# A change to a kernel

A Trainium2 kernel in raw Bass. Each change is traced through the code before it is run; then its result is given, and at the end why.

## The inputs

From the reference program:

~~~python
D_MODEL = 2048
BATCH = 1
SEQ = 256
DEPTH = 1
N_META = 16
CONV_CH = D_MODEL
CONV_WIDTH = 31
GLA_HEADS = 4
GLA_DK = D_MODEL // 2 // GLA_HEADS
GLA_DV = D_MODEL // GLA_HEADS
GLA_GATE_RANK = 16
GLA_TAU = 16.0
GLA_CHUNK = 64
PEER_HEADS = 8
PEER_NKEYS = 128
PEER_N = PEER_NKEYS * PEER_NKEYS
PEER_DK = 256
PEER_TOPK = 16
PEER_TOKEN_BLOCK = 128
EPS = 1e-6
COL_CONV = 2 * CONV_CH
COL_Q = GLA_HEADS * GLA_DK
COL_K = GLA_HEADS * GLA_DK
COL_V = GLA_HEADS * GLA_DV
COL_R = GLA_HEADS * GLA_DV
COL_A = GLA_GATE_RANK
COL_MERGE = 2 * D_MODEL
COL_TOTAL = COL_CONV + COL_Q + COL_K + COL_V + COL_R + COL_A + COL_MERGE
N_MEM = 256
N_MIXERS = 2
EXPAND = 2
INNER = EXPAND * D_MODEL
XA_HEADS = 4
XA_WIDTH = INNER // 4
XA_DIM = XA_WIDTH // XA_HEADS
MIX_WIDTH = INNER - XA_WIDTH
DN_HEAD_DIM = 128
DN_V_HEADS = MIX_WIDTH // DN_HEAD_DIM
DN_QK_HEADS = DN_V_HEADS // 2
DN_QK_WIDTH = DN_QK_HEADS * DN_HEAD_DIM
DN_CONV = 4
DN_CHUNK = 64
SB_HEAD_DIM = 128
SB_BLOCK = 128
def setup_inputs(seed=0):
    out = dict(first_inputs(seed))
    for name, value in second_inputs(seed + 1).items():
        if name != "x":
            out[name + "_2"] = value
    return out
def setup_inputs(seed=0):
    import zlib
    import numpy as np
    out = dict(_drawn_inputs(seed))
    spreads = {}
    factors = {'conv_ln_g': 2.966,
     'conv_ln_b': 3.087,
     'gla_norm_g': 3.449,
     'norm_g_2': 3.802,
     'mem_norm_g_2': 8.0,
     'xa_q_norm_g_2': 8.0,
     'xa_k_norm_g_2': 8.0,
     'dn_out_norm_g_2': 6.136}
    for name, (base, spread) in spreads.items():
        noise = np.random.default_rng([zlib.crc32(name.encode()), seed]).standard_normal(out[name].shape)
        drawn = base * np.exp(spread * noise) if base else spread * noise
        out[name] = __import__('jax').numpy.asarray(drawn.astype(out[name].dtype))
    for name, factor in factors.items():
        out[name] = (out[name] * factor).astype(out[name].dtype)
    return out
~~~

## The kernel

This version passes the check below. Parts that the changes do not touch are left out, as marked.

~~~python
import itertools
import math
from contextlib import ExitStack, contextmanager
import concourse.bass as bass
from concourse import mybir
F32 = mybir.dt.float32
U32 = mybir.dt.uint32
ALU = mybir.AluOpType
ACT = mybir.ActivationFunctionType
AX = mybir.AxisListType
ds = bass.ds
P = 128
D = 2048
# ... lines 14 to 17 left out
MT = TX // P
# ... lines 19 to 37 left out
GSUB = 16
PH, NKEY, PTOP = 8, 128, 16
CD = 1280
DH = 128
# ... lines 42 to 63 left out
def build(nc, a, out):
# ... lines 65 to 84 left out
    with outer:
# ... lines 86 to 91 left out
        iota = tensor("iota", [P, NKEY])
# ... lines 93 to 98 left out
        mem = tensor("mem", [P, MEM])
# ... lines 100 to 108 left out
        def load_panels(sp, source, turns, g0, first=1):
# ... lines 110 to 126 left out
        NT, NSUB = 2 * GH, GC // GSUB
        FS = 5
        first = [x for j in range(KT) for x in (("a", j), ("b", j))]
# ... lines 130 to 142 left out
        rT, bT, S = spot(16896, KT, TX), spot(20992, NT, T), spot(23168, NT, GDV)
# ... lines 144 to 169 left out
        with phase() as c:
# ... lines 171 to 183 left out
            with nc.Block() as block:
# ... lines 185 to 427 left out
                def _(act):
                    at = [2 * KT]
                    def evict_to(upto):
                        for n in range(at[0], upto):
# ... lines 432 to 435 left out
                            if kind in "kq":
                                nc.scalar.activation(kq[:, t if kind == "k" else NT + t, :], src[:, 0:T], ACT.Copy).then_inc(kq_out, 1)
                            elif kind == "v":
                                nc.scalar.activation(vm[:, t, :], src[:, 0:NM], ACT.Copy).then_inc(v_out, 1)
                                nc.scalar.activation(vT[:, t, :], src[:, NM:T], ACT.Copy).then_inc(v_out, 1)
# ... lines 441 to 454 left out
                    def fade(x, src, by):
                        nc.scalar.activation(x, src, ACT.Exp, scale=1.0 / GTAU).then_inc(by, 1)
                    def kt_evict(n, L):
                        act.wait_ge(kt_done, n + 1)
                        nc.scalar.activation(kdt[0:L, :, :], PS[0:L, 0:2, :].rearrange("p b (t n) -> p (b t) n", n=P),
                                             ACT.Copy).then_inc(kt_out, 1)
                    def vt_evict(n, L):
                        act.wait_ge(vt_done, n + 1)
                        nc.scalar.activation(vt[0:L, :, :], PS[0:L, 0:4, :], ACT.Copy).then_inc(vt_out, 1)
                    def o_norm(n):
# ... lines 465 to 470 left out
                        nc.scalar.activation(rsn[:, 0, :], ssn, ACT.Sqrt, bias=eps_c[:, :], scale=1.0 / GDV).then_inc(o_roots, 1)
                    def o_evict(n):
                        act.wait_ge(o_inv, n + 1)
                        for h in range(GH):
                            nc.scalar.activation(o_tok[:, h, :], PS[:, h, :], ACT.Copy, scale=rsn[:, 1, h:h + 1]).then_inc(o_out, 1)
# ... lines 476 to 482 left out
                    for m, rows in enumerate((P, P, NM)):
                        nc.scalar.activation(ss[0:rows, 1, m:m + 1], ss[0:rows, 0, m:m + 1], ACT.Sqrt,
                                             bias=eps_c[0:rows, :], scale=1.0 / D).then_inc(rt_done, 1)
                    act.wait_ge(par_in, 16)
                    for k in range(1, KT, 2):
                        act.wait_ge(tr, k + 1)
                        nc.scalar.activation(xT[:, k, :], PS[:, norm_bank(k), 0:T], ACT.Copy,
                                             scale=pcol("norm1_g", k)).then_inc(ev_act, 1)
# ... lines 491 to 496 left out
                    nc.scalar.activation(alT, PS[0:GRANK, 0, 0:T], ACT.Copy).then_inc(al_out, 1)
                    for half in range(2):
                        evict_to(34 + 2 * half)
                        tb, col, _ = PAR["b_alpha"]
                        for t in range(4 * half, 4 * half + 4):
                            act.wait_ge(z_ready, t + 1)
                            nc.scalar.activation(bT[:, t, :], PS[:, t % 4, 0:T], ACT.Identity,
                                                 bias=par[:, tb, col + t:col + t + 1]).then_inc(z_out, 1)
                    act.wait_ge(z_out, NT)
                    nc.scalar.activation(ls, bT, ACT.Abs).then_inc(lg, 1)
                    act.wait_ge(lg, 1)
                    nc.scalar.activation(ls, ls, ACT.Exp, scale=-1.0).then_inc(lg, 1)
                    act.wait_ge(lg, 2)
                    nc.scalar.activation(ls, ls, ACT.Ln, bias=1.0).then_inc(lg, 1)
# ... lines 511 to 524 left out
                    nc.scalar.activation(rstd, PS[:, 1, 0:TX], ACT.Sqrt, bias=eps_c[:, :], scale=1.0 / D).then_inc(root, 1)
                    evict_to(54)
                    act.wait_ge(normed, 1)
                    for k in range(KT):
                        nc.scalar.activation(conv_y[:, k, :], conv_y[:, k, :], ACT.Silu, bias=pcol("conv_ln_b", k),
                                             scale=pcol("conv_ln_g", k)).then_inc(conv_act, 1)
# ... lines 531 to 557 left out
                def _(dve):
# ... lines 559 to 582 left out
                    def chunk_diffs(n):
# ... lines 584 to 589 left out
                        for sub in range(NSUB):
# ... lines 591 to 596 left out
                            ins = nc.vector.tensor_tensor(qs[:, :, sub * GSUB:w], b[:, :, sub * GSUB:w],
                                                          r.broadcast_to([P, NT, GSUB]), ALU.subtract)
                        ins.then_inc(diffs, 1)
                    def ks_mul(n, half):
                        k0 = NM + n * GC
                        for sub in range(NSUB):
                            w = (sub + 1) * GSUB
                            x = ks(half, sub)
                            ins = nc.vector.tensor_tensor(x, x, kq[:, NT // 2 * half:NT // 2 * (half + 1), k0:k0 + w], ALU.mult)
                        ins.then_inc(muls, 1)
# ... lines 607 to 626 left out
                    def state(n, half):
                        dve.wait_ge(s_done, 2 * n + half + 1)
                        for t in range(4 * half, 4 * half + 4):
                            if n == 0:
                                ins = nc.vector.tensor_copy(S[:, t, :], PS[:, t % 4, :])
                            else:
                                ins = nc.vector.scalar_tensor_tensor(S[:, t, :], S[:, t, :], dec[:, t, :], PS[:, t % 4, :],
                                                                     ALU.mult, ALU.add)
                        ins.then_inc(s_out, 1)
# ... lines 636 to 644 left out
                    nc.vector.tensor_tensor_reduce(out=S[:, 0:4, :].rearrange("p t n -> p (t n)"), in0=xtok[:, 1, :], in1=xtok[:, 1, :],
                                                   scale=1.0, scalar=0.0, op0=ALU.mult, op1=ALU.add,
# ... lines 647 to 665 left out
                    done = 0
                    tb, col, _ = PAR["conv_b"]
                    for g in range(KT // 2):
                        dve.wait_ge(glu, 2 * g + 2)
                        for tap in range(CONV_W):
                            for j in (2 * g, 2 * g + 1):
                                src = hp[:, j % 4, tap:tap + TX]
                                w = cw[:, tap * KT + j:tap * KT + j + 1]
                                if tap == 0:
                                    ins = nc.vector.tensor_scalar(acc[:, j % 4, :], src, w, par[:, tb, col + j:col + j + 1],
                                                                  ALU.mult, ALU.add)
                                else:
                                    dve.wait_ge(taps_done, done - 1)
                                    dst = acc[:, j % 4, :] if tap < CONV_W - 1 else conv_y[:, j, :]
                                    ins = nc.vector.scalar_tensor_tensor(dst, src, w, acc[:, j % 4, :], ALU.mult, ALU.add)
                                ins.then_inc(taps_done, 1)
# ... lines 682 to 699 left out
                    nc.vector.tensor_tensor(conv_y, conv_y, mu.unsqueeze(1).broadcast_to([P, KT, TX]), ALU.subtract).then_inc(centred, 1)
# ... lines 701 to 712 left out
                    nc.vector.tensor_tensor(conv_y, conv_y, rstd.unsqueeze(1).broadcast_to([P, KT, TX]), ALU.mult).then_inc(normed, 1)
# ... lines 714 to 739 left out
        HN, US, GS, VS, OS = MT * PH, 4, 4, 4, 4
# ... lines 741 to 745 left out
        W1 = spot(4096, NKEY, P)
        weights_of = (W0, W1)
        Ug = spot(12544, US, D)
        mem_tok, kraw, grow = spot(16640, MT, D), spot(20736, 2 * PH, P), spot(33536, D)
        keyT, memT = spot(31488, 2 * PH, P), spot(27392, KT, TX)
        scores = (spot(33536, PH, 2 * NKEY), spot(25344, PH, 2 * NKEY))
        q2T = spot(22272, 2, 2, TX)
        first, second = spot(22272, OS, NKEY), spot(22272 + OS * NKEY, OS, NKEY)
        Vg = spot(23296, GS, CG)
        Vd = spot(23296 + GS * CG, VS, CD)
        assert 23296 + GS * CG + VS * CD <= 31488
# ... lines 757 to 763 left out
        keys, wall, turned = piece(MT, 2, P), piece(MT, P), piece(3, P)
        ex, den, rden = piece(HN, PTOP), piece(HN), piece(HN)
        dots, gel, negmax = piece(2, PTOP), piece(PTOP), piece(HN)
        assert _o[0] <= 22272
        _o[0] = 23296
        sw2, cand, cand2 = piece(2, NKEY), piece(PTOP * PTOP), piece(PTOP * PTOP)
        val, idxf, posf, best = piece(2, PTOP), piece(2, PTOP), piece(2, PTOP), piece(HN, PTOP)
        hot, ssp, ssm = piece(2, PTOP, PTOP), piece(MT, 8), piece(2, MT)
        rs2, ssf = piece(2, MT), piece(6, MT)
        assert _o[0] <= 25344
        LOWEST = -3.0e38
        LINKS = 20
        WS = 5
        wts = ring[:, :, :, :].rearrange("p s k n -> p (s k n)")[:, 0:WS * KT * P].rearrange("p (s k n) -> p s k n", k=KT, n=P)
        wt_in = [sem(f"wt_in{s}") for s in range(WS)]
        ab_in = sem("wab_in")
# ... lines 780 to 797 stand in the diff
            vg_in = [sem(f"vg_in{s}") for s in range(GS)]
            vd_in = [sem(f"vd_in{s}") for s in range(VS)]
            with nc.Block() as block:
                @block.sync
                def _(sp):
                    for m in range(MT):
                        sp.dma_start(mem_tok[:, m, :], a["mem_2"][0, m * P:(m + 1) * P, :]).then_inc(m_in, 16)
                    load_panels(sp, wout_panel, 2, G_WO)
                    load_panels(sp, wq_panel, 2, G_WQ, 0)
                    load_turn(sp, kvk_panel, 0, G_KK)
                    load_turn(sp, kvv_panel, 0, G_KV)
                    sp.wait_ge(found, HN)
                    sp.wait_ge(tile_ready, KV_END)
                    for i in range(NKEY):
                        if i >= VS:
                            sp.wait_ge(vd_used, i - VS + 1)
                        sp.dma_start(Vd[:, i % VS, :], a["peer_vd"][i * P:(i + 1) * P, :]).then_inc(vd_in[i % VS], 16)
                        if i == 80:
                            sp.wait_ge(vd_used, 32)
                            sp.dma_start(frow, a["normf_g"].unsqueeze(0).broadcast_to([P, D])).then_inc(f_in, 16)
                            sp.dma_start(wab, a["dn_ab"]).then_inc(ab_in, 16)
                    for s in range(WS):
                        sp.wait_ge(vd_used, min(16 * (s + 1), NKEY - 1))
                        sp.dma_start(wts[:, s, :, :], a["dn_tiles"][48 + s]).then_inc(wt_in[s], 16)
                @block.gpsimd
                def _(pool):
                    for m in range(MT):
                        nc.gpsimd.dma_start(h_tok[:, m, :], a["x"][0, m * P:(m + 1) * P, :]).then_inc(x_in, 16)
                    for n, name in enumerate(("peer_k1", "peer_k2")):
                        nc.gpsimd.dma_start(kraw[:, n * PH:(n + 1) * PH, :],
                                            a[name][0].rearrange("h n d -> n h d")).then_inc(k_in, 16)
                    nc.gpsimd.dma_start(grow, a["norm2_g"][0:1, :].broadcast_to([P, D])).then_inc(g_in, 16)
                    for n in range(HN):
                        pool.wait_ge(found, n + 1)
                        for j in range(PTOP):
                            at = n * PTOP + j
                            if at >= US:
                                pool.wait_ge(u_used, at - US + 1)
                                pool.sem_inc(pool_step, 1)
                            nc.gpsimd.indirect_dma_start(
                                Ug[:, at % US, :], None, a["peer_u"][0],
                                bass.IndirectOffsetOnAxis(ap=idx[:, n, j:j + 1], axis=0)).then_inc(u_in[at % US], 16)
                    pool.wait_ge(exp_ready, HN)
# ... lines 841 to 846 stand in the diff
                            nc.gpsimd.indirect_dma_start(
                                Vg[:, at % GS, :], None, a["peer_vg"],
                                bass.IndirectOffsetOnAxis(ap=idx[:, n, j:j + 1], axis=0)).then_inc(vg_in[at % GS], 16)
                    pool.wait_ge(x_in, 32)
                    pool.wait_ge(k_in, 32)
                    pool.wait_ge(g_in, 16)
                @block.tensor
                def _(pe):
                    def h_transposes(p):
                        pe.wait_ge(h_added, 2 * p + 2)
                        if p == 0:
                            pe.wait_ge(kt_out, 1)
                        elif p >= 2:
# ... lines 860 to 865 left out
                    def mem_transposes(n):
# ... lines 867 to 869 left out
                        elif n >= 2:
# ... lines 871 to 876 left out
                    for p in range(2 * RING):
# ... lines 878 to 887 left out
                        if p == 0:
                            pe.wait_ge(k_in, 32)
                            for n in range(2 * PH):
# ... lines 891 to 898 left out
                    def score_products(h):
# ... lines 900 to 903 left out
                        elif h >= 2:
                            pe.wait_ge(sc_out, 2 * h - 2)
                        for m in range(MT):
                            for side in range(2):
# ... lines 908 to 911 left out
                    for h in range(PH):
                        s = h % RING
                        pe.wait_ge(slot_loaded[s], 16 * (G_WQ // RING + 1 + h // RING))
                        for side in range(2):
# ... lines 916 to 920 left out
                            for k in range(KT):
# ... lines 922 to 926 left out
                                last = nc.tensor.matmul(PS[:, n % 4, 0:TX], ring[:, s, k, side * P:(side + 1) * P], xnT[:, k, :],
                                                        start=(k == 0), stop=(k == KT - 1))
                            last.then_inc(tile_ready, 1)
                            if h and side == 0:
                                score_products(h - 1)
                    score_products(PH - 1)
                    pe.wait_ge(mt_out, KT)
                    for s in range(RING):
                        pe.wait_ge(slot_loaded[s], 16 * (G_KK // RING + 1))
                        for h in range(TPP):
                            t = s * TPP + h
                            if t < 4:
                                pe.wait_ge(q_out, 2 * PH - 3 + t)
                            else:
                                pe.wait_ge(kk_taken, t - 3)
# ... lines 942 to 945 left out
                    for s in range(RING):
                        pe.wait_ge(slot_loaded[s], 16 * (G_KV // RING + 1))
                        for m in range(MT):
                            t = s * MT + m
                            if t < 4:
                                pe.wait_ge(kk_taken, TPI - 3 + t)
                            else:
                                pe.wait_ge(kv_taken, t - 3)
# ... lines 954 to 957 left out
                    def pick_transposes(m):
                        pe.wait_ge(found, PH * (m + 1))
                        if m == 0:
                            pe.wait_ge(sc_out, 2 * PH)
                        else:
                            pe.wait_ge(it_out, m)
                        for side in range(2):
                            nc.tensor.transpose(PS[:, 5, side * P:(side + 1) * P], keys[:, m, side, :], ident[:, :])
                        pe.wait_ge(w_ready, PH * (m + 1))
                        nc.tensor.transpose(PS[:, 5, 2 * P:3 * P], wall[:, m, :], ident[:, :]).then_inc(it_done, 1)
                    def dense(i, m):
                        pe.wait_ge(vd_in[i % VS], 16 * (i // VS + 1))
                        if i == 0:
                            pe.wait_ge(w_out, NKEY // 4 * (m + 1))
                            if m == 0:
                                pe.wait_ge(kv_taken, TPI)
                                pe.wait_ge(sc_out, 2 * PH)
                        for at in range(0, CD, BANK):
                            w = min(BANK, CD - at)
                            to = PS[:, 2 * m + at // BANK, :] if w == BANK else PS[:, 4 + m, 0:w]
                            last = nc.tensor.matmul(to, weights_of[m][:, i, :], Vd[:, i % VS, at:at + w],
                                                    start=(i == 0), stop=(i == NKEY - 1))
                        return last
                    for m in range(MT):
                        pick_transposes(m)
                        for t in range(P):
# ... lines 984 to 990 stand in the diff
                            if m and t % 32 == 31:
                                dense(t // 32, 0)
                    for i in range(NKEY):
                        if i >= VS:
                            dense(i, 0)
                        last = dense(i, 1)
                        if i < NKEY - 1:
                            last.then_inc(vd_used, 1)
                        else:
                            last.then_inc(y_dense, 1)
# ... lines 1001 to 1010 left out
                def _(act):
                    def h_evict(p):
                        act.wait_ge(ht_done, p + 1)
                        for k in range(2):
                            nc.scalar.activation(xnT[:, 2 * p + k, :], PS[:, 4 + p % 2, k * TX:(k + 1) * TX], ACT.Copy,
                                                 scale=pcol("norm2_g", 2 * p + k)).then_inc(ht_out, 1)
# ... lines 1017 to 1021 left out
                    def mem_evict(n):
                        act.wait_ge(mt_done, n + 1)
                        for k in range(2):
                            nc.scalar.activation(memT[:, 2 * n + k, :], PS[:, 6 + n % 2, k * TX:(k + 1) * TX], ACT.Copy,
                                                 scale=pcol("mem_norm_g_2", 2 * n + k)).then_inc(mt_out, 1)
                    for p in range(2 * RING):
                        if p == 1:
                            act.wait_ge(kt_tr, 1)
                            nc.scalar.activation(keyT, PS[:, 4:8, :].rearrange("p b (t n) -> p (b t) n", n=P), ACT.Copy).then_inc(kt_out, 1)
# ... lines 1031 to 1035 left out
                            nc.scalar.activation(ssm[:, 1, :], ssm[:, 0, :], ACT.Sqrt, bias=eps_c[:, :], scale=1.0 / D).then_inc(m_roots, 1)
                        if p == 2:
                            act.wait_ge(m_scale, 1)
                            for m in range(MT):
                                nc.scalar.activation(mem_tok[:, m, :], mem_tok[:, m, :], ACT.Copy,
                                                     scale=ssm[:, 0, m:m + 1]).then_inc(m_scaled, 1)
# ... lines 1042 to 1051 left out
                    nc.scalar.activation(rs2[:, 1, :], rs2[:, 0, :], ACT.Sqrt, bias=eps_c[:, :], scale=1.0 / D).then_inc(h_roots, 1)
                    def score_evict(h):
# ... lines 1054 to 1057 left out
                        for m in range(MT):
                            nc.scalar.activation(scores[m][:, h, :], PS[:, 4 + h % 2, m * 2 * NKEY:(m + 1) * 2 * NKEY], ACT.Copy,
                                                 scale=rs2[:, 0, m:m + 1]).then_inc(sc_out, 1)
                    def gates(n):
                        act.wait_ge(max_ready, n + 1)
                        nc.scalar.activation(ex[:, n, :], best[:, n, :], ACT.Exp, bias=negmax[:, n:n + 1],
                                             accum_out=den[:, n:n + 1]).then_inc(exp_ready, 1)
                    def gelu(n):
                        act.wait_ge(u_used, PTOP * (n + 1))
                        if n:
                            act.wait_ge(w_ready, n)
                        nc.scalar.activation(gel, dots[:, n % 2, :], ACT.Gelu).then_inc(gelu_ready, 1)
                    def w_evict(g):
                        m, t = divmod(4 * g, P)
                        act.wait_ge(oh_used, 4 * g + 4)
                        nc.scalar.activation(weights_of[m][:, :, t:t + 4].rearrange("p i t -> p t i"),
                                             PS[:, 6 + g % 2, :].rearrange("p (t i) -> p t i", i=NKEY), ACT.Copy).then_inc(w_out, 1)
# ... lines 1075 to 1082 stand in the diff
                            if h >= 2:
                                act.wait_ge(sc_done, h - 1)
                            nc.scalar.activation(q2T[:, h % 2, side, :], PS[:, (2 * h + side) % 4, 0:TX], ACT.Copy).then_inc(q_out, 1)
                            if h and side == 0:
                                score_evict(h - 1)
                        if h in (4, 6):
                            gates(h // 2 - 2)
# ... lines 1090 to 1098 stand in the diff
                                nc.scalar.activation(kx[:, t, :], PS[:, t % 4, 0:TX], ACT.Copy).then_inc(kk_taken, 1)
                        if n in (4, 5):
                            for t in range(4 * (n - 4), 4 * (n - 3)):
                                act.wait_ge(tile_ready, TPI + TPP * G_KV + t + 1)
# ... lines 1103 to 1118 stand in the diff
                        act.wait_ge(y_added, 2 * m + 2)
                        if m:
                            act.wait_ge(f_squares, 2)
                        total(0, h_tok, m)
                        act.wait_ge(f_squares, 2 * m + 1)
                        nc.scalar.activation(ssf[:, 2, m:m + 1], ssf[:, 0, m:m + 1], ACT.Sqrt, bias=eps_c[:, :], scale=1.0 / D).then_inc(f_roots, 1)
                        act.wait_ge(y_ready, m + 1)
                        total(1, y_tok, m)
                        act.wait_ge(f_chain, 3 * m + 2)
                        nc.scalar.activation(ssf[:, 4, m:m + 1], ssf[:, 1, m:m + 1], ACT.Sqrt, bias=eps_c[:, :], scale=1.0 / D).then_inc(f_roots, 1)
                    for k in range(1, KT, 4):
                        act.wait_ge(nt_done, k // 2 + 1)
                        for j in (k - 1, k):
                            nc.scalar.activation(hT[:, j, :], PS[:, j // 2, (j % 2) * TX:(j % 2 + 1) * TX], ACT.Copy,
                                                 scale=pcol("norm_g_2", j)).then_inc(nt_out, 1)
                @block.vector
                def _(dve):
# ... lines 1136 to 1153 left out
                    def search(n):
                        m, h = divmod(n, PH)
                        src = scores[m][:, h, :].rearrange("p (s k) -> p s k", s=2)
                        at = [n * LINKS]
                        def then(ins):
                            at[0] += 1
                            ins.then_inc(chain, 1)
# ... lines 1161 to 1178 left out
                        for side in range(2):
                            yield from top16(val[:, side, :], keyi[:, side, :], src[:, side, :], sw2[:, side, :])
                        dve.wait_ge(chain, at[0])
                        then(nc.vector.tensor_copy(idxf, keyi[:, :, :]))
                        then(nc.vector.tensor_tensor(cand.rearrange("p (a b) -> p a b", b=PTOP),
                                                     val[:, 0, :].unsqueeze(2).broadcast_to([P, PTOP, PTOP]),
                                                     val[:, 1, :].unsqueeze(1).broadcast_to([P, PTOP, PTOP]), ALU.add))
# ... lines 1186 to 1191 left out
                        then(nc.vector.tensor_scalar(posi[:, 2, :], posi[:, 0, :], PTOP - 1, None, ALU.bitwise_and))
# ... lines 1193 to 1196 left out
                        then(nc.vector.tensor_tensor(hot, posf.unsqueeze(3).broadcast_to([P, 2, PTOP, PTOP]),
                                                     iota[:, 0:PTOP].unsqueeze(1).unsqueeze(1).broadcast_to([P, 2, PTOP, PTOP]),
                                                     ALU.is_equal))
                        yield
                        dve.wait_ge(chain, at[0])
                        then(nc.vector.tensor_tensor(hot, hot, idxf.unsqueeze(2).broadcast_to([P, 2, PTOP, PTOP]), ALU.mult))
                        yield
                        dve.wait_ge(chain, at[0])
                        picked = keys[:, m, :, h * PTOP:(h + 1) * PTOP]
                        then(nc.vector.tensor_reduce(picked, hot, axis=AX.X, op=ALU.add))
                        yield
                        dve.wait_ge(chain, at[0])
                        nc.vector.scalar_tensor_tensor(idx[:, n, :], picked[:, 0, :], float(NKEY), picked[:, 1, :],
                                                       ALU.mult, ALU.add).then_inc(found, 1)
                        assert at[0] == LINKS * (n + 1), at
                    def weights(n):
                        m, h = divmod(n, PH)
                        dve.wait_ge(exp_ready, n + 1)
                        nc.vector.reciprocal(rden[:, n:n + 1], den[:, n:n + 1]).then_inc(den_ready, 1)
                        dve.wait_ge(den_ready, n + 1)
# ... lines 1217 to 1231 stand in the diff
                    for n in range(HN):
                        runs = beside.get(n, ())
                        steps = itertools.chain.from_iterable(search(later) for later in runs)
                        for j in range(PTOP):
                            at = n * PTOP + j
                            dve.wait_ge(u_in[at % US], 16 * (at // US + 1))
                            nc.vector.tensor_tensor_reduce(out=Ug[:, at % US, :], in0=Ug[:, at % US, :],
                                                           in1=xn_tok[:, n // PH, :], scale=1.0, scalar=0.0, op0=ALU.mult,
                                                           op1=ALU.add, accum_out=dots[:, n % 2, j:j + 1]).then_inc(u_used, 1)
                            if j == 2 and n:
# ... lines 1242 to 1255 stand in the diff
                            at = n * PTOP + j
                            hc = h_tok[:, m, CD:D]
                            dve.wait_ge(vg_in[at % GS], 16 * (at // GS + 1))
                            if at:
                                dve.wait_ge(vg_used, at)
                            nc.vector.scalar_tensor_tensor(hc, Vg[:, at % GS, :], wall[:, m, h * PTOP + j:h * PTOP + j + 1], hc,
                                                           ALU.mult, ALU.add).then_inc(vg_used, 1)
                    dve.wait_ge(y_dense, 1)
                    dve.wait_ge(f_in, 16)
                    def add_dense(m):
# ... lines 1266 to 1336 left out
        before = [{kind: sum(1 for x in tiles[:n] if x[0] == kind) for kind in "xcz"} for n in range(NTILE + 1)]
# ... lines 1338 to 1341 left out
        for i in range(NG):
# ... lines 1343 to 1349 left out
            for name, n in inner:
# ... lines 1351 to 1353 left out
                done = upto
# ... lines 1355 to 1384 left out
        SC, XS = DH ** -0.5, XD ** -0.5
# ... lines 1386 to 1406 left out
        with phase() as c:
# ... lines 1408 to 1421 left out
            with nc.Block() as block:
# ... lines 1423 to 1452 left out
                def _(pool):
                    at = [0]
                    def link(ins):
                        at[0] += 1
                        ins.then_inc(mchain, 1)
# ... lines 1458 to 1475 left out
                    for i in range(NG):
                        for l in range(LEV):
                            for m in range(MT):
# ... lines 1479 to 1484 left out
                                nc.gpsimd.tensor_tensor(No[:, m, :, :], NT_[:, m, :, :],
                                                        lev[:, l:l + 1, :].broadcast_to([P, VG, P]), ALU.mult).then_inc(no_ready, 1)
                @block.tensor
                def _(pe):
                    at = [0, 0]
                    def fill(name):
                        assert plan[at[0]][0] == name, (plan[at[0]], name)
                        at[0] += 1
                        while at[1] < upto[at[0] - 1]:
# ... lines 1494 to 1504 left out
                            ins = nc.tensor.matmul(bank_of(n), wts[:, n % WS, k, :], hT[:, k, :], start=(k == 0),
                                                   stop=(k == KT - 1))
                            if k == KT - 1:
                                ins.then_inc(tile_done, 1)
# ... lines 1509 to 1699 left out
                def _(act):
                    at = [0]
                    def drain(name):
                        for n in range(at[0], finished_before(name)):
                            kind, _, dst = tiles[n]
                            had = before[n][kind]
                            if kind == "x":
                                act.wait_ge(tile_done, n // 2 * 2 + 2)
                                nc.scalar.activation(A2[:, dst, :], bank_of(n), ACT.Copy).then_inc(xq_taken, 1)
# ... lines 1709 to 1721 left out
                    def norm_roots(n):
                        _, per, scale, _ = norm_jobs[n]
# ... lines 1724 to 1736 left out
                    def out_roots(i):
# ... lines 1738 to 1740 left out
                        nc.scalar.activation(rto[:, :, :], PS[:, 4:6, :].rearrange("p b (t n) -> p (b t) n", n=TX), ACT.Sqrt,
                                             bias=eps_c[:, :], scale=1.0 / DH).then_inc(o_roots, 1)
# ... lines 1743 to 1769 left out
                    for h in range(XH):
                        for m in range(MT):
                            n = MT * h + m
                            act.wait_ge(mx, 2 * MT * (h + 1))
                            nc.scalar.activation(xs[:, n, :], PS[:, 4, m * TX:(m + 1) * TX], ACT.Exp,
                                                 bias=red[:, 1, n:n + 1], scale=XS, accum_out=red[:, 2, n:n + 1]).then_inc(e_done, 1)
# ... lines 1776 to 1857 left out
                def _(dve):
                    at = [0]
                    def evict(n):
                        kind, wt, dst = tiles[n]
                        had = before[n][kind]
                        if kind == "c":
# ... lines 1864 to 1867 left out
                            for d in range(DCONV):
                                j = PD - d
                                tap = dcw[:, j * (CQKV // P) + wt:j * (CQKV // P) + wt + 1]
                                if d == 0:
                                    ins = nc.vector.tensor_scalar(to, src, tap, None, ALU.mult)
                                else:
                                    dve.wait_ge(conv_chain, DCONV * had + d)
                                    ins = nc.vector.scalar_tensor_tensor(to[:, d:], src[:, 0:TX - d], tap, to[:, d:],
# ... lines 1876 to 1941 left out
                    for i in range(NG):
# ... lines 1943 to 1988 left out
                        for l in range(1, LEV):
                            for m in range(MT):
                                dve.wait_ge(y_done, i * ((LEV - 1) * MT) + ((l - 1) * MT + m + 1))
                                y = cols4(YT[:, m, :, :], l, 1)
                                ins = nc.vector.tensor_tensor(y, y, packed4(4 + m, l), ALU.subtract)
                                if l < LEV - 1:
                                    ins.then_inc(fixed, 1)
                                    y = cols4(Y[:, m, :, :], l, 0)
                                    ins = nc.vector.tensor_tensor(y, y, packed4(2 + m, l), ALU.subtract)
# ... lines 1998 to 2044 left out
    for at, w in ((C_MERGE, w_co), (C_MERGE + D, w_go)):
# ... lines 2046 to 2050 left out
    for name, (t, at, rows) in PAR.items():
# ... lines 2052 to 2070 left out
~~~

## The check

Each version is built for the chip and then run in the instruction-level simulator with its race detector on. The run must end, and the outputs must be finite and agree with the reference within bounds. A version can fail by a data race, a semaphore race, a deadlock, NaN or inf, wrong values, a read of memory that it has not written, or a refusal by the build. The simulator fills memory that was never written with NaN and refuses most reads of bytes that still belong to an earlier tile.

## Change 1, to the kernel above

~~~diff
--- before.py
+++ after.py
@@ -780,18 +780,24 @@
         wab = spot(4096 + 3200, KT, AB)
         beside = {0: (2, 3), 1: (4, 5), 2: (6, 7)}
         beside.update({n: (n + 5,) for n in range(3, HN - 5)})
-        FIRST_HOT = 12
+        FIRST_HOT = PH + 1
+        STEPS = (HN - FIRST_HOT) * PTOP
+        def hot_tokens(at):
+            s = at - FIRST_HOT * PTOP
+            return range(s * P // STEPS, (s + 1) * P // STEPS) if s >= 0 else range(0)
         with phase() as c:
             (x_in, g_in, k_in, m_in, f_in, kt_tr, kt_out, h_added, h_squares, ht_done, ht_out, m_squares, m_roots,
              m_scale, m_scaled, mt_done, mt_out, h_sum, h_roots, h_scale, xn_done, q_out, sc_done, sc_out, chain, max_ready,
-             exp_ready, found, den_ready, u_used, gelu_ready, w_ready, kk_taken, kv_taken, it_done, it_out, oh_ready, oh_used, w_done,
+             exp_ready, found, den_ready, u_used, gelu_ready, w_ready, kk_taken, kv_taken, it_done, it_out, hot_chain, hot_act,
+             hot_dve, hot_pool, oh_used, w_done,
              w_out, vd_used, vg_used, y_dense, y_added, f_squares, f_roots, f_scale, y_ready, f_chain, xn2_ready, nt_done,
              nt_out, pool_step, dve_step, pe_step) = (sem("p_" + n) for n in (
                 "x_in", "norm2_in", "keys_in", "mem_in", "normf_in", "keys_transposed", "keys_out", "h_added", "h_squares",
                 "h_transposed", "h_transposed_out", "mem_squares", "mem_roots", "mem_scale", "mem_scaled", "mem_transposed", "mem_out", "h_sum",
                 "h_roots", "h_scale", "xn_done", "q_out", "scores_done", "scores_out", "search_chain", "max_ready", "exp_ready",
                 "found", "den_ready", "u_used", "gelu_ready", "weights_ready", "kk_taken", "kv_taken", "picks_transposed",
-                "picks_out", "onehot_ready", "onehot_used", "scatter_done", "scatter_out", "vd_used", "vg_used", "y_dense",
+                "picks_out", "onehot_chain", "onehot_act", "onehot_dve", "onehot_pool", "onehot_used", "scatter_done",
+                "scatter_out", "vd_used", "vg_used", "y_dense",
                 "y_added", "f_squares", "f_roots", "f_scale", "y_ready", "f_chain", "xn2_ready", "xn2_transposed", "hT_out", "pool_step",
                 "dve_step", "pe_step"))
             u_in = [sem(f"u_in{s}") for s in range(US)]
@@ -841,6 +847,12 @@
                     for n in range(HN):
                         for j in range(PTOP):
                             at = n * PTOP + j
+                            if at == GS:
+                                for t in range(3, P, 4):
+                                    pool.wait_ge(it_out, MT)
+                                    pool.wait_ge(oh_used, P + t - OS + 1)
+                                    nc.gpsimd.tensor_scalar(second[:, t % OS, :], iota[:, :], turned[:, 1, t:t + 1], None,
+                                                            ALU.is_equal).then_inc(hot_pool, 1)
                             if at >= GS:
                                 pool.wait_ge(vg_used, at - GS + 1)
                                 pool.sem_inc(pool_step, 1)
@@ -984,7 +996,14 @@
                             n = m * P + t
                             if t % 4 == 0 and n >= 8:
                                 pe.wait_ge(w_out, n // 4 - 1)
-                            pe.wait_ge(oh_ready, n + 1)
+                            if m == 0:
+                                pe.wait_ge(hot_act, n + 1)
+                            else:
+                                pe.wait_ge(hot_dve, t + 1)
+                                if t % 4 == 2:
+                                    pe.wait_ge(hot_act, P + t // 4 + 1)
+                                elif t % 4 == 3:
+                                    pe.wait_ge(hot_pool, t // 4 + 1)
                             last = nc.tensor.matmul(PS[:, 6 + (n // 4) % 2, (t % 4) * P:(t % 4 + 1) * P], second[:, n % OS, :],
                                                     first[:, n % OS, :], start=True, stop=True)
                             last.then_inc(oh_used, 1)
@@ -1075,8 +1094,24 @@
                     def picks_evict(m):
                         act.wait_ge(it_done, m + 1)
                         if m:
-                            act.wait_ge(oh_ready, P * m)
+                            act.wait_ge(hot_act, P)
                         nc.scalar.activation(turned, PS[:, 5, 0:3 * P].rearrange("p (a n) -> p a n", n=P), ACT.Copy).then_inc(it_out, 1)
+                    links = [0]
+                    def chained(ins):
+                        links[0] += 1
+                        ins.then_inc(hot_chain, 1)
+                        act.wait_ge(hot_chain, links[0])
+                    def hot(x, side, t):
+                        chained(nc.scalar.activation(x, iota[:, :], ACT.Abs, bias=turned[:, side, t:t + 1], scale=-1.0))
+                        return nc.scalar.activation(x, x, ACT.Relu, bias=1.0, scale=-1.0)
+                    def hots(t):
+                        act.wait_ge(it_out, 1)
+                        if t >= OS:
+                            act.wait_ge(oh_used, t - OS + 1)
+                        x = first[:, t % OS, :]
+                        chained(hot(x, 0, t))
+                        nc.scalar.activation(x, x, ACT.Copy, scale=turned[:, 2, t:t + 1])
+                        hot(second[:, t % OS, :], 1, t).then_inc(hot_act, 1)
                     for h in range(PH):
                         for side in range(2):
                             act.wait_ge(tile_ready, TPI + TPP * G_WQ + 2 * h + side + 1)
@@ -1090,9 +1125,6 @@
                     score_evict(PH - 1)
                     done = 2
                     for n in range(HN):
-                        for later in beside.get(n, ()):
-                            gates(later)
-                            done += 1
                         if n in (2, 3):
                             for t in range(4 * (n - 2), 4 * (n - 1)):
                                 act.wait_ge(tile_ready, TPI + TPP * G_KK + t + 1)
@@ -1103,16 +1135,26 @@
                                 act.wait_ge(found, PH)
                                 nc.scalar.activation(vx[:, t % MT, (t // MT) * PW:(t // MT + 1) * PW], PS[:, t % 4, 0:PW],
                                                      ACT.Copy).then_inc(kv_taken, 1)
-                        if n == FIRST_HOT - 2:
+                        if n == PH:
                             picks_evict(0)
-                        if n >= FIRST_HOT:
-                            for g in range(8 * (n - FIRST_HOT), 8 * (n - FIRST_HOT) + 8):
-                                w_evict(g)
+                        for j in range(PTOP):
+                            for t in hot_tokens(n * PTOP + j):
+                                hots(t)
+                                if t % 4 == 3 and t > 3:
+                                    w_evict(t // 4 - 1)
+                        for later in beside.get(n, ()):
+                            gates(later)
+                            done += 1
                         gelu(n)
                     assert done == HN
+                    w_evict(P // 4 - 1)
                     picks_evict(1)
-                    for g in range(P // 4, MT * P // 4):
-                        w_evict(g)
+                    for t in range(2, P, 4):
+                        act.wait_ge(oh_used, P + t - OS + 1)
+                        hot(second[:, t % OS, :], 1, t).then_inc(hot_act, 1)
+                        if t > 2:
+                            w_evict((P + t) // 4 - 1)
+                    w_evict(MT * P // 4 - 1)
                     def total(n, src, m):
                         nc.scalar.activation(junk, src[:, m, :], ACT.Square, accum_out=ssf[:, n, m:m + 1]).then_inc(f_squares, 1)
                     for m in range(MT):
@@ -1217,15 +1259,16 @@
                         dve.wait_ge(gelu_ready, n + 1)
                         nc.vector.scalar_tensor_tensor(wall[:, m, h * PTOP:(h + 1) * PTOP], gel, rden[:, n:n + 1], ex[:, n, :],
                                                        ALU.mult, ALU.mult).then_inc(w_ready, 1)
-                    def one_hots(n):
-                        m, t = divmod(n, P)
-                        if t == 0:
-                            dve.wait_ge(it_out, m + 1)
-                        if n >= OS:
-                            dve.wait_ge(oh_used, n - OS + 1)
-                        nc.vector.tensor_scalar(second[:, n % OS, :], iota[:, :], turned[:, 1, t:t + 1], None, ALU.is_equal)
-                        nc.vector.tensor_scalar(first[:, n % OS, :], iota[:, :], turned[:, 0, t:t + 1], turned[:, 2, t:t + 1],
-                                                ALU.is_equal, ALU.mult).then_inc(oh_ready, 1)
+                    def one_hots(t):
+                        if t % 4 == 0:
+                            dve.wait_ge(oh_used, P + t + 1 - OS + 1)
+                            nc.vector.tensor_tensor(second[:, 0:2, :], iota[:, :].unsqueeze(1).broadcast_to([P, 2, NKEY]),
+                                                    turned[:, 1, t:t + 2].unsqueeze(2).broadcast_to([P, 2, NKEY]),
+                                                    ALU.is_equal)
+                        elif t % 4 > 1:
+                            dve.wait_ge(oh_used, P + t - OS + 1)
+                        nc.vector.tensor_scalar(first[:, t % OS, :], iota[:, :], turned[:, 0, t:t + 1], turned[:, 2, t:t + 1],
+                                                ALU.is_equal, ALU.mult).then_inc(hot_dve, 1)
                     for n in range(2):
                         for _ in search(n):
                             pass
@@ -1242,14 +1285,12 @@
                                 weights(n - 1)
                             for _ in range(len(runs) + (j % 4 == 3)):
                                 next(steps, None)
-                            if n >= FIRST_HOT:
-                                for t in range(2):
-                                    one_hots(2 * (at - FIRST_HOT * PTOP) + t)
                         for _ in steps:
                             pass
                     weights(HN - 1)
-                    for n in range(P, MT * P):
-                        one_hots(n)
+                    dve.wait_ge(it_out, MT)
+                    for t in range(P):
+                        one_hots(t)
                     for n in range(HN):
                         m, h = divmod(n, PH)
                         for j in range(PTOP):
~~~

### Trace

**Step 1, the hunks in order.**
1. `FIRST_HOT` goes from 12 to `PH + 1` = 9. `STEPS` and `hot_tokens(at)` are new. Semaphore `oh_ready` is replaced by `hot_chain`, `hot_act`, `hot_dve` and `hot_pool`, with four matching names.
2. Pool: at `at == GS` in the Vg loop, 32 `tensor_scalar` instructions write `second` slot 3 for half 1.
3. PE: the waits before each scatter matmul into banks 6 and 7.
4. ACT: `picks_evict` waits on `hot_act`. New helpers `chained`, `hot` and `hots` write `first` and `second`.
5. ACT: `gates(later)` moves below the kk/kv evictions.
6. ACT: `picks_evict(0)` moves to n = 8, the half 0 one-hots and `w_evict` are interleaved, and half 1 slot 2 is written after `picks_evict(1)`.
7. DVE: `one_hots(t)` is rewritten for half 1 only.
8. DVE: the one-hots inside the u loop are removed. `wait_ge(it_out, MT)` is added after `weights(HN - 1)`.

**Step 2, names and counts.** The old tuple had one entry between `it_out` and `oh_used`. The new one has four, and the strings have `onehot_chain`, `onehot_act`, `onehot_dve`, `onehot_pool` in the same order. STEPS = 7·16 = 112. At s = 0 the range is 0..0, at s = 6 it is 6..7 (768//112 = 6, 896//112 = 8), and at s = 111 it is 126..127. The ranges tile 0..127 once. ACT's local `hot` shadows the tensor `hot` only inside ACT's function; the DVE search still sees the tensor.

**Step 3, is the ACT one-hot the right value?** The Abs gives |turned − iota|, and the Relu with `bias=1.0, scale=-1.0` gives max(0, 1 − |d|). The keys are whole numbers (previously compared by `is_equal`), so the result is exactly 1 at the match and 0 elsewhere. `first` is then scaled by `turned[:, 2, t:t+1]`, which equals the old `is_equal, mult`. Constants of this form occur already: `ACT.Ln, bias=1.0` and `ACT.Exp, scale=-1.0`. Per-partition bias and scale pointers are legal on ScalarE.

**Step 4, ACT's in-place chain.** Abs increments `hot_chain` and ACT waits for it, then Relu reads x. For `first`, that Relu is also wrapped in `chained`, so Copy reads a finished x. For t = 0 the links are 1 (Abs), 2 (Relu) and 3 (second's Abs), and the last Relu increments `hot_act`. Copy carries no increment: can PE read `first` early? ScalarE is a strict FIFO in the Trainium skill's PSUM page, with engine-attached updates firing on completion. The final Relu is two engine instructions after Copy, and the Abs between has been waited for. Parent DVE code published `second` the same way through the following instruction's increment. The order rests on that FIFO.

**Step 5, half 0 loops.** hots(0..3) have no slot wait. hots(4) waits for `oh_used` 1, matmul 0, slot 0. At t = 7 `w_evict(0)` waits for `oh_used` 4, then `w_out` = 1. PE's n = 8 needs `w_out` ≥ 1, met. hots(8) needs `oh_used` 5, whose matmul 4 needs only `hot_act` 5. Middle, t = 63: `w_evict(14)` needs 60. PE n = 64 needs `w_out` 15, met by it. Last, t = 127: `w_evict(30)`, then after the loop `w_evict(31)` with `oh_used` 128. No cycle.

**Step 6, can ACT at n = 8 or 9 starve DVE?** `picks_evict(0)` needs `w_ready` 8. DVE's `weights(7)` runs at n = 8, j = 2 and needs `gelu_ready` 8, given by gelu(7) in the previous ACT trip, and `exp_ready` 8, given in trip 2. During trips 9..15 hots depend only on PE and `it_out` 1. DVE trip n needs gelu(n−1) only. gates(n+5) waits for a search that DVE runs in its own trip n, so its move down is harmless. In trip 4 the kv eviction waits for `found` 8, and search(7) runs in DVE trip 2, which needs only gelu(1). gates(9) now follows it. This also closes.

**Step 7, half 1 first trips.** `picks_evict(1)` overwrites `turned` after `hot_act` 128. Its half 0 readers are all ACT, so the old DVE reader is gone with its wait. `it_out` becomes 2. DVE t = 0 waits for `oh_used` 128+1−4+1 = 126: matmuls 124 and 125, slots 0 and 1, are finished. It writes both `second` slots and `first[0]`. t = 1 needs no wait, since `first[1]` was last read by matmul 125. t = 2 waits for 127, t = 3 for 128. ACT t = 2 waits for 127 and raises `hot_act` to 129; PE asks P + 0 + 1 = 129. Pool t = 3 waits for 128 and raises `hot_pool` to 1; PE asks 1.

**Step 8, half 1 later trips.** ACT t = 6 waits for 131, raises `hot_act` to 130, then `w_evict(32)` waits for 132, whose matmuls 128..131 have all their inputs. PE n = 136 asks `w_out` 33, given there. t = 126: ACT waits for 251, raises `hot_act` to 160, then `w_evict(62)`; PE asks 128+31+1 = 160. `w_evict(63)` waits for 256. All of 32..63 occur once. PE t = 127 asks `hot_pool` 32, and Pool makes 32. Each group is evicted before its bank of 6 and 7 is written again.

**Step 9, does Pool block something needed?** It has issued Vg gathers 0..3 and then sits in the one-hots. DVE consumes Vg only after all `one_hots`, and Vd comes from SP. `dense(0..3, 0)` need Vd slots 0..3, which SP loads without `vd_used`. The Pool instructions touch SBUF only. Their Q7 shares are partition-local: iota, `turned` and `second` keep the same partitions, and `turned` comes from ACT behind `it_out` 2.

**Step 10, new operand shapes.** The DVE `tensor_tensor` takes iota as [P, 2, 128] and `turned[:, 1, t:t+2]` as [P, 2, 128] by broadcast, both in SBUF from partition 0. The output is `second[:, 0:2, :]`. At t = 124 it reads 124..125, inside P.

**Step 11, earlier writes into overlapped memory.** `q2T` shares 22272..23296 with `first` and `second` (TX = 256 from MT = 2). ACT's hots follow `picks_evict(0)`, which depends on PE after all score products. W0 is now written from trip 9 instead of trip 12, beside searches 14 and 15. Its address is in a left-out line. W0 must live beside Vg and Vd through `dense`, so it cannot cover 23296..31488, where scores[1] and the printed search scratch lie. Scores[0] is finished by `found` 8. W1 (4096..20480) overlaps Ug (12544..20736), but its first write follows gelu(15), which waits for `u_used` 256.

**Step 12, weighing.** No count, slot or cycle fails. The riskiest new access is the split write of `second` and `first` by three engines in half 1. It is closed by `pe.wait_ge(hot_dve, t + 1)` with the waits on `hot_act` and `hot_pool`, and on the reuse side by `oh_used`. Remaining doubt lies in W0's unseen address and the uncounted Copy in `hots`. The forecast is a pass.

Verdict before the run: it passes the check (chance of passing: 84 in 100).

### Result

The version failed with a data race.

~~~text
RaceCondition: Single-core race (core 0)
READ(mem) without proper synchronization with prior op WRITE(mem) which is Activation instruction #998, but this READ is only synchronized with Activation instructions through #996.
Prior Instruction I-12615 : ACT Activation wait:S[p_onehot_act]>=128 out=[dt.float32@mem_set+21504:[[35584, 128], [1, 384]]] in=[dt.float32@PS_set+2560:[[4096, 128], [1, 384]], 0, 1, 0] func=ActivationFunctionType.Copy  update:S[p_picks_out]++1
Current Instruction I-12617 : ACT Activation wait:S[p_onehot_used]>=127 out=[dt.float32@mem_set+23040:[[35584, 128], [1, 128]]] in=[dt.float32@iota_set:[[128, 128], [1, 128]], dt.float32@mem_set+21634:[[35584, 128], [1, 1]], -1, 0] func=ActivationFunctionType.Abs  update:S[p_onehot_chain]++1
~~~

## Trying a fix

Both instructions in the message are ACT's. I-12615, #998, is the Copy in `picks_evict(1)`: it waits for `hot_act` >= 128, writes `turned` (384 elements from 21504) and raises `it_out`. I-12617 is the Abs of half 1 at t = 2, since P + 2 - OS + 1 = 127. It reads its bias `turned[:, 1, 2:3]` at 21504 + 128 + 2 = 21634. The new line `for t in range(2, P, 4):` makes ACT a reader of the second `turned`, but its only wait, `oh_used` >= 127, covers matmul 126 of half 0, which precedes that Copy. Queue order does not make the write visible. `hots` has `act.wait_ge(it_out, 1)` for half 0; DVE and Pool wait for `it_out` >= MT in half 1. ACT needs that same wait. One wait between the Copy and the loop covers all 32 readers. Other printed readers of `turned` already have theirs.

~~~diff
--- before.py
+++ after.py
@@ -1150,4 +1150,5 @@
                     w_evict(P // 4 - 1)
                     picks_evict(1)
+                    act.wait_ge(it_out, MT)
                     for t in range(2, P, 4):
                         act.wait_ge(oh_used, P + t - OS + 1)
~~~

The second `it_out` increment is attached to the Copy itself, so the wait for 2 orders every half 1 Abs after the whole write of `turned`. It cannot deadlock: the Copy stands before it and needs only half 0 events. No count changes. The remaining risk is a fault that the stop hid in half 1, such as the three writers of `second` or Pool's instructions; their slot waits 126 to 128 and later recount correctly, so a pass is likely. Chance of passing: 88 in 100.

The patched version passed the check.

The pass confirms that the missing wait was the only fault the check found; the patched version was not run on a chip. The patch cures the fault, gives up no part of the change, and adds no order beyond what the first Abs needs. The forecast's "needs only half 0 events" is false: the Copy follows `it_done` 2, and `pick_transposes(1)` waits for `found` and `w_ready` 16, which include the picks of half 1.

## Why change 1 failed

The deciding rule is the message's: program order on ACT does not order a read after a write. Before the change ACT wrote `turned` and DVE alone read it, behind `dve.wait_ge(it_out, m + 1)`.

A chip would likely be harmed. The Trainium skill's VectorE page warns that a same-engine read-after-write is not safe without a semaphore between two consecutive ops, and reports a ScalarE accumulator output read stale as the next op's `scale`. The Copy and the first Abs are consecutive on ACT; that this Copy's output would be read stale as `bias` is inferred from that report.

The trace in hindsight. Step 7 went wrong. It wrote "`it_out` becomes 2" and then "ACT t = 2 waits for 127 and raises `hot_act` to 129". It checked the reuse of slots in `second`, but never asked what orders ACT's own read of `turned` after the Copy.

The printed code showed the gap: `hots`, Pool and DVE each wait for `it_out` before they read `turned`, and ACT's half 1 loop does not. Step 4 had followed the `hot_chain` waits that stand before ACT reads its own result, but did not carry this to `turned`.

Its doubt about the uncounted Copy in `hots` is not the fault; that Copy stands in the patched version too. Nor is W0's address, the other doubt of step 12, which the patched version leaves alone. Step 12 named the semaphores that guard PE's reads and the reuse of slots, not the one missing for `turned`.

To carry over. When a change moves the reading of a buffer onto the engine that writes it, look for a wait that stands before the first read and can be met only after the write has completed: on the write's own increment, or on one that is ordered after it. Pointer `bias` and `scale` operands count as reads. A wait whose counted increments all come before the write, as `oh_used` >= 127 here, does not order the read after it.
